# A change to a kernel

A Trainium2 kernel in Tile. Each change is traced through the code before it is run; then its result is given, and at the end why.

## The inputs

From the reference program:

~~~python
D_MODEL = 1024
BATCH = 1
SEQ = 1024
DEPTH = 1
MIX_WIDTH = D_MODEL
HEAD_DIM = 64
A_WIDTH = MIX_WIDTH // 2
B_WIDTH = MIX_WIDTH - A_WIDTH
A_GROUPS = A_WIDTH // HEAD_DIM
A_GROUP_DIM = A_WIDTH // A_GROUPS
B_HEADS = B_WIDTH // HEAD_DIM
CHUNK = 128
Q_BLOCK = 128
D_FF = ((8 * D_MODEL // 3 + 255) // 256) * 256
COL_A_U = 0
COL_A_V = COL_A_U + A_WIDTH
COL_B_Q = COL_A_V + A_WIDTH
COL_B_K = COL_B_Q + B_WIDTH
COL_B_V = COL_B_K + B_WIDTH
COL_B_F = COL_B_V + B_WIDTH
IN_COLS = COL_B_F + B_HEADS
RMS_EPS = 1e-6
LN_EPS = 1e-5
kernel_name = "hymba_gmlp_fox_hybrid_block"
_first_inputs = setup_inputs
_narrow_inputs = setup_inputs
~~~

The reference program's inputs, by name, type and shape:

~~~text
x: float32 [1, 1024, 1024]
pre_mix_gain: float32 [1, 1024]
w_in: float32 [1, 1024, 2568]
ln_v_gain: float32 [1, 512]
ln_v_bias: float32 [1, 512]
w_spatial: float32 [1, 8, 128, 128]
b_spatial: float32 [1, 8, 128]
b_forget: float32 [1, 8]
out_norm_a_gain: float32 [1, 512]
out_norm_b_gain: float32 [1, 512]
w_out: float32 [1, 1024, 1024]
post_mix_gain: float32 [1, 1024]
pre_ffn_gain: float32 [1, 1024]
w_ffn_in: float32 [1, 1024, 5632]
w_ffn_out: float32 [1, 2816, 1024]
post_ffn_gain: float32 [1, 1024]
~~~

## The kernel

This version passes the check below. Parts that the changes do not touch are left out, as marked.

~~~python
from contextlib import ExitStack
import concourse.bass as bass
import concourse.tile as tile
from concourse import mybir
from concourse._compat import with_exitstack
F32 = mybir.dt.float32
F32R = mybir.dt.float32r
AF = mybir.ActivationFunctionType
ALU = mybir.AluOpType
PSUM = bass.MemoryType.PSUM
P = 128
S = 1024
D = 1024
NT = S // P
KT = D // P
AW = 512
NH = 8
HD = 64
NPAIR = NH // 2
NG = 8
DFF = 2816
NF = DFF // P
RMS_EPS = 1e-6
LN_EPS = 1e-5
BIG = 3.0e38
CHUNKS = [1] + [2] * 9 + [3]
# ... lines 27 to 32 stand in the diff
    x = io["x"]
    def pool(name, side=None, space=None):
        kw = dict(name=name, bufs=1, reuse_waits="tile")
        if side is not None:
            kw["side"] = side
        if space is not None:
            kw["space"] = space
        return tc.tile_pool(**kw)
# ... lines 41 to 48 stand in the diff
        uid[0] += 1
        return const.tile([P, n], F32, tag=f"{tag}{n}", name=f"{tag}{n}_{uid[0]}", bufs=16 if n == 1 else 6)
    def stage(name):
        return const.tile([P, 1040], F32, tag="stage", name=name, bufs=3)
# ... lines 53 to 62 stand in the diff
        r = small()
        nc.gpsimd.tensor_tensor(out=r, in0=m, in1=mhalf, op=ALU.pow)
        return r
    def split(src, hi, lo, lo_eng=None):
        nc.scalar.copy(out=hi, in_=src)
        (lo_eng or nc.vector).tensor_tensor(out=lo, in0=src, in1=hi.bitcast(F32), op=ALU.subtract)
    def mm3(o, ah, al, bh, bl, first, last):
# ... lines 70 to 77 stand in the diff
            v = tp.rearrange("p (k t) -> p k t", t=P)
            split(v, hi[:, 4 * b:4 * b + 4, :], lo[:, 4 * b:4 * b + 4, :])
    def tok(t):
        return slice((t % 4) * P, (t % 4) * P + P)
    vs_cm = pool("vsp", side="right")
    vsp = vs_cm.__enter__()
    vs = [vsp.tile([P, NH, 2 * HD], F32R, tag=f"vs{t}", name=f"vs{t}") for t in range(NT)]
    ntp_cm = pool("ntp", side="right")
    ntp = ntp_cm.__enter__()
    nth = [ntp.tile([P, KT, 512], F32R, tag=f"nth{i}", name=f"nth{i}") for i in range(2)]
    ntl = [ntp.tile([P, KT, 512], F32R, tag=f"ntl{i}", name=f"ntl{i}") for i in range(2)]
    fp_cm = pool("fp", side="right")
    fp = fp_cm.__enter__()
    wp_cm = pool("wp")
    wp = wp_cm.__enter__()
    ap_cm = pool("apath")
    ap = ap_cm.__enter__()
    mixd = ap.tile([P, NT, AW], F32, tag="mixd", name="mixd")
    gv = ap.tile([P, AW], F32, tag="gv", name="gv")
    bv = ap.tile([P, AW], F32, tag="bv", name="bv")
    ga = ap.tile([P, AW], F32, tag="ga", name="ga")
# ... lines 99 to 101 left out
    xp_cm = pool("xp")
    xp = xp_cm.__enter__()
    def load_pair(src, width, name, k2, fine=False):
        raw = stage(f"raw_{name}_{k2}")[:, :2 * width].rearrange("p (a w) -> p a w", a=2)
        rows = src[k2 * 2 * P:(k2 + 1) * 2 * P, :].rearrange("(a p) w -> p a w", p=P)
        wh = wp.tile([P, 2, 520], F32R, tag="wch", name=f"wh_{name}_{k2}", bufs=WB)
        wl = wp.tile([P, 2, 520], F32R, tag="wcl", name=f"wl_{name}_{k2}", bufs=WB)
        if fine:
            for a in range(2):
                nc.sync.dma_start(out=raw[:, a, :], in_=rows[:, a, :])
                split(raw[:, a, :], wh[:, a, :width], wl[:, a, :width], nc.gpsimd if a else nc.vector)
        else:
            nc.sync.dma_start(out=raw, in_=rows)
            split(raw, wh[:, :, :width], wl[:, :, :width], nc.gpsimd if k2 % 2 else nc.vector)
        return [(wh[:, a, :], wl[:, a, :]) for a in range(2)]
# ... lines 117 to 159 stand in the diff
        if t + 2 < NT:
            xts[t + 2] = norm_load(t + 2)
        if t + 1 < NT:
# ... lines 163 to 172 stand in the diff
                nc.vector.tensor_tensor(out=fz[:, :, t], in0=o[:, 256:264], in1=bfb, op=ALU.add)
    xp_cm.__exit__(None, None, None)
    up_cm = pool("up")
    up = up_cm.__enter__()
    def ft(name):
        return fp.tile([P, NH * NT], F32, tag=name, name=name)
    z = fz.rearrange("p h t -> p (h t)")
    az, e, u1, d1, lf = ft("az"), ft("e"), ft("u1"), ft("d1"), ft("lf")
    ct = fp.tile([P, P], F32, tag="ct", name="ct")
    car = fp.tile([P, NH, NT], F32, tag="car", name="car")
    crow = fp.tile([P, P], F32, tag="crow", name="crow")
    def log_f():
        nc.vector.scalar_tensor_tensor(out=az, in0=z, scalar=-1.0, in1=z, op0=ALU.mult, op1=ALU.max)
        nc.scalar.activation(e, az, AF.Exp, scale=-1.0)
        nc.vector.tensor_scalar(out=u1, in0=e, scalar1=1.0, scalar2=None, op0=ALU.add)
        nc.scalar.activation(lf, u1, AF.Ln)
        nc.vector.tensor_scalar(out=d1, in0=u1, scalar1=-1.0, scalar2=None, op0=ALU.add)
        nc.vector.tensor_tensor(out=d1, in0=e, in1=d1, op=ALU.subtract)
        nc.vector.reciprocal(out=u1, in_=u1)
        nc.vector.tensor_tensor(out=d1, in0=d1, in1=u1, op=ALU.mult)
# ... lines 193 to 210 left out
    wv = load_chunk(io["w_av"], AW, "av")
    for dst, src in ((gv, "ln_v_gain"), (bv, "ln_v_bias"), (ga, "out_norm_a_gain")):
        nc.sync.dma_start(out=dst, in_=io[src].partition_broadcast(P))
    nc.sync.dma_start(out=bs, in_=io["b_spatial_t"])
    wsr = stage("wsr")[:, :NG * P].rearrange("p (g s) -> p g s", s=P)
    nc.sync.dma_start(out=wsr, in_=io["w_spatial_t"])
    nc.gpsimd.affine_select(out=wsr, in_=wsr, pattern=[[0, NG], [1, P]], base=0, channel_multiplier=-1,
                            compare_op=ALU.is_ge, fill=0.0)
    split(wsr, wsh, wsl, nc.gpsimd)
    log_f()
    vp = {}
    def gate_mix(j):
        vh, vl = vp[j]
        for b in range(4):
            o = bank("S", f"sg_{j}_{b}").rearrange("p (g c d) -> p g c d", c=4, d=HD)
            for g in range(2):
                gg = 2 * b + g
                cs = slice(gg * HD, (gg + 1) * HD)
                mm3(o[:, g], wsh[:, gg, :], wsl[:, gg, :], vh[:, :, cs], vl[:, :, cs], True, True)
            for g in range(2):
                gg = 2 * b + g
# ... lines 232 to 242 stand in the diff
        v = up.tile([P, AW], F32, tag="v", name=f"v_{t}", bufs=3)
        nc.scalar.activation(v, o, AF.Gelu)
        st = small(6, "bn")
        nc.vector.bn_stats(out=st, in_=v)
        mv = small(2, "mv")
        nc.vector.bn_aggr(out=mv, in_=st)
        r = rstd(mv[:, 1:2], 1.0, LN_EPS)
        nc.vector.scalar_tensor_tensor(out=v, in0=v, scalar=mv[:, 0:1], in1=gv, op0=ALU.subtract, op1=ALU.mult)
        nc.vector.scalar_tensor_tensor(out=v, in0=v, scalar=r, in1=bv, op0=ALU.mult, op1=ALU.add)
        if t % 4 == 0:
            vp[t // 4] = [up.tile([P, 4, AW], F32R, tag=f"v{s}", name=f"v{s}_{t}", bufs=1) for s in "hl"]
        vh, vl = vp[t // 4]
# ... lines 255 to 263 stand in the diff
        nc.scalar.activation(a, o, AF.Gelu)
        nc.vector.tensor_tensor(out=a, in0=a, in1=mixd[:, t, :], op=ALU.mult)
        ss = small()
        nc.scalar.activation(mixd[:, t, :], a, AF.Square, accum_out=ss)
        r = rstd(ss, AW, RMS_EPS)
        nc.vector.scalar_tensor_tensor(out=a, in0=a, scalar=r, in1=ga, op0=ALU.mult, op1=ALU.mult)
        nc.sync.dma_start(out=an_d[t * P:(t + 1) * P, :], in_=a)
    up_cm.__exit__(None, None, None)
    ap_cm.__exit__(None, None, None)
# ... lines 273 to 295 stand in the diff
            cbs[2 * p + h] = c
    def qk_steps(p):
        for h in range(2):
            qs[2 * p + h] = qk_tile("q", f"q_{p}_{h}", 4)
            k1s[2 * p + h] = qk_tile("k1", f"k1_{p}_{h}", 4)
        k2s[p] = qk_tile("k2", f"k2_{p}", 2)
        lo, hi = slice(0, HD), slice(HD, 2 * HD)
        for which in range(2):
            oo = [bank("mm", f"qk_{p}_{which}_{half}") for half in range(2)]
            for k in range(KT):
                w = qw[p, which, k // 2]
                for half in range(2):
                    mm3(oo[half], w[:, 0, k % 2, :], w[:, 1, k % 2, :], nth[half][:, k, :], ntl[half][:, k, :],
                        k == 0, k == KT - 1)
                    if k == KT - 1:
                        o = oo[half]
                        ts = slice(half * 512, half * 512 + 512)
                        if which == 0:
                            for h in range(2):
                                own, oth = (lo, hi) if h == 0 else (hi, lo)
                                qt = qs[2 * p + h]
                                nc.scalar.activation(qt[own, ts], o[own, :], AF.Copy, scale=-0.125)
                                nc.vector.scalar_tensor_tensor(out=qt[oth, ts], in0=o[own, :], scalar=-0.125,
                                                               in1=qt[own, ts].bitcast(F32), op0=ALU.mult,
                                                               op1=ALU.subtract)
                        else:
                            ka, kb = [k1s[2 * p + h][:, :].bitcast(F32) for h in range(2)]
                            split(o, k1s[2 * p][:, ts], k2s[p][:, ts])
                            nc.sync.dma_start(out=kb[lo, ts], in_=ka[hi, ts])
                            nc.sync.dma_start(out=kb[hi, ts], in_=ka[hi, ts])
                            nc.sync.dma_start(out=ka[hi, ts], in_=ka[lo, ts])
                    yield
            if p + 1 < NPAIR:
                qk_load(p + 1, which)
    class Block:
        def __init__(self, unit, i):
            self.u, self.i = unit, i
            self.n = (i + 1) * P
            self.nm = f"{unit.hh}_{i}"
        def prep(self):
            i, n, hh = self.i, self.n, self.u.hh
            self.sm = sm = at.tile([P, S], F32, tag="sm", name=f"sm_{self.nm}", bufs=SMB)
            nc.gpsimd.tensor_scalar(out=sm[:, :n], in0=cbs[hh][:, :n], scalar1=csq[:, hh * NT + i:hh * NT + i + 1],
                                    scalar2=1.0, op0=ALU.add, op1=ALU.mult)
            nc.gpsimd.affine_select(out=sm[:, i * P:n], in_=sm[:, i * P:n], pattern=[[-1, P]], base=0,
                                    channel_multiplier=1, compare_op=ALU.is_ge, fill=BIG)
        def scores(self):
            n, hh, sm = self.n, self.u.hh, self.sm
# ... lines 344 to 373 stand in the diff
                    pt = u.pt(j0 // 4)
                    jw = min(4, jn - j)
                    split(tp[:, j * P:(j + jw) * P].rearrange("p (j q) -> p j q", q=P), pt[0][:, :jw, qs_],
                          pt[1][:, :jw, qs_])
    class Unit:
        def __init__(self, p, m, h):
            self.p, self.m, self.h = p, m, h
            self.hh = 2 * p + h
            self.nm = f"{self.hh}_{m}"
            self.blocks = [Block(self, 2 * m), Block(self, 2 * m + 1)]
            self.pts = {}
        def pt(self, j4):
            if j4 not in self.pts:
                self.pts[j4] = [at.tile([P, 4, 2 * P], F32R, tag=f"pt{s}", name=f"pt{s}_{self.nm}_{j4}", bufs=PTB)
                                for s in "hl"]
            return self.pts[j4]
        def values(self):
            m, hh = self.m, self.hh
            o = bank("O", f"o_{self.nm}")
            for j in range(2 * m + 2):
                c0 = 0 if j <= 2 * m else P
                pth, ptl = [t[:, j % 4, c0:] for t in self.pt(j // 4)]
                if j == 0:
                    nc.tensor.matmul(o[:, :2 * P], vs[j][:, hh, :], pth, start=True, stop=False)
# ... lines 398 to 420 stand in the diff
                                  .rearrange("(r q) c -> q r c", q=P), in_=bt)
    wo_cm = pool("wo", side="right")
    woh, wol = [], []
    def load_wo(k):
        wo = wo_pool[0]
        raw = stage(f"woraw{k}")[:, :D]
# ... lines 427 to 461 stand in the diff
            order = [(3, 0), (0, 0), (3, 1), (0, 1), (2, 0), (1, 0), (2, 1), (1, 1)]
        else:
            order = [(0, 0), (3, 0), (0, 1), (3, 1), (1, 0), (2, 0), (1, 1), (2, 1)]
        units += [Unit(p, m, h) for m, h in order]
    blocks = [b for u in units for b in u.blocks]
    NB = len(blocks)
# ... lines 468 to 488 stand in the diff
        if n + 3 < NB:
            if (n + 3) % PB == 0 and n + 3 > 0:
                cb_load((n + 3) // PB)
# ... lines 492 to 545 stand in the diff
    n2p = n2_cm.__enter__()
    n2h = [n2p.tile([P, KT, 512], F32R, tag=f"n2h{i}", name=f"n2h{i}") for i in range(2)]
    n2l = [n2p.tile([P, KT, 512], F32R, tag=f"n2l{i}", name=f"n2l{i}") for i in range(2)]
    gu_cm = pool("gua")
    gu_pools = [gu_cm.__enter__()]
    mx_cm = pool("mix")
    mx = mx_cm.__enter__()
    gb = mx.tile([P, AW], F32, tag="gb", name="gb")
    junk = mx.tile([P, AW], F32, tag="junk", name="junk")
    gpm = mx.tile([P, D], F32, tag="gpm", name="gpm")
    gpf = mx.tile([P, D], F32, tag="gpf", name="gpf")
    nc.sync.dma_start(out=gpm, in_=io["post_mix_gain"].partition_broadcast(P))
    def vs_tile(slot, name):
# ... lines 559 to 585 stand in the diff
                                           op0=ALU.mult, op1=ALU.mult)
        nc.vector.tensor_tensor(out=xt, in0=xt, in1=tmp, op=ALU.add)
        nc.sync.dma_start(out=h_d[t * P:(t + 1) * P, :], in_=xt)
        s2 = small()
        nc.scalar.activation(tmp, xt, AF.Square, accum_out=s2)
        r = rstd(s2, D, RMS_EPS)
        nc.vector.scalar_tensor_tensor(out=tmp, in0=xt, scalar=r, in1=gpf, op0=ALU.mult, op1=ALU.mult)
        normed[t] = tmp
    def norm2_tr(t):
        transposed(lambda k: normed[t][:, k * P:(k + 1) * P], n2h[t // 4][:, :, tok(t)], n2l[t // 4][:, :, tok(t)],
                   f"n2{t}")
    gw = {}
    def gu_load(f):
        for which in range(2):
            raw = stage(f"graw_{f}_{which}")[:, :D].rearrange("p (k c) -> p k c", c=P)
            nc.sync.dma_start(out=raw, in_=io["w_gu"][which * NF + f])
            pl = gu_pools[f % 2]
            wh = pl.tile([P, KT, P], F32R, tag="gh", name=f"gh_{f}_{which}", bufs=2)
            wl = pl.tile([P, KT, P], F32R, tag="gl", name=f"gl_{f}_{which}", bufs=2)
            split(raw, wh, wl)
            gw[f, which] = (wh, wl)
    x_load(0)
    merge_start(2)
    nc.sync.dma_start(out=gb, in_=io["out_norm_b_gain"].partition_broadcast(P))
    nc.sync.dma_start(out=gpf, in_=io["pre_ffn_gain"].partition_broadcast(P))
    x_load(1)
# ... lines 612 to 625 stand in the diff
            norm2_tr(t - 1)
        if t == 4:
            gu_load(0)
    mx_cm.__exit__(None, None, None)
    wo_cm.__exit__(None, None, None)
    vs_cm.__exit__(None, None, None)
    ff_cm = pool("ffn")
# ... lines 633 to 638 stand in the diff
        for f in range(sum(CHUNKS[:c]), sum(CHUNKS[:c + 1])):
            if f > 0:
                gu_load(f)
            h_ = ff.tile([P, S], F32R, tag="fh", name=f"fh_{f}", bufs=3)
            l_ = ff.tile([P, S], F32R, tag="fl", name=f"fl_{f}", bufs=3)
# ... lines 644 to 651 stand in the diff
                if f == 0 and half == 0:
                    norm2_tr(NT - 1)
                s = ff.tile([P, 512], F32, tag="silu", name=f"silu_{f}_{half}", bufs=2)
                nc.scalar.activation(s, og, AF.Silu)
                fx = ff.tile([P, 512], F32, tag="fx", name=f"fx_{f}_{half}", bufs=2)
                nc.vector.tensor_tensor(out=fx, in0=ou, in1=s, op=ALU.mult)
                hs = slice(half * 512, half * 512 + 512)
                split(fx, h_[:, hs], l_[:, hs], nc.gpsimd)
            raw = stage(f"oraw_{f}")[:, :D]
            nc.sync.dma_start(out=raw, in_=io["w_ffn_out"][f * P:(f + 1) * P, :])
            wh = ff.tile([P, D], F32R, tag="oh", name=f"oh_{f}", bufs=3)
            wl = ff.tile([P, D], F32R, tag="ol", name=f"ol_{f}", bufs=3)
            split(raw, wh, wl)
            vh_.append(wh)
            vl_.append(wl)
        if c == 0:
            acc = [ff.tile([P, D], F32, tag=f"acc{t}", name=f"acc{t}") for t in range(NT)]
            gpo = ff.tile([P, D], F32, tag="gpo", name="gpo")
            nc.sync.dma_start(out=gpo, in_=io["post_ffn_gain"].partition_broadcast(P))
        for t in range(NT):
            ts = slice(t * P, (t + 1) * P)
            if c == NCH - 1:
# ... lines 674 to 680 stand in the diff
                for j in range(CHUNKS[c]):
                    mm3(o, fh[j][:, ts], fl[j][:, ts], vh_[j][:, cs], vl_[j][:, cs], j == 0, j == CHUNKS[c] - 1)
                if c == 0:
                    nc.scalar.copy(out=acc[t][:, cs], in_=o)
                else:
# ... lines 686 to 705 stand in the diff
def kernel(**inputs):
    import numpy as np
    import concourse.bacc as bacc
    from concourse.bass_utils import run_bass_kernel_spmd
    a = {k: np.asarray(v) for k, v in inputs.items()}
    w_in = a["w_in"][0]
    w_gu = a["w_ffn_in"][0]
    def tiles(w, n):
        return w.reshape(KT, P, n, P).transpose(2, 1, 0, 3)
    arrays = {
        "x": a["x"][0],
        "w_au": w_in[:, 0:512],
        "w_av": w_in[:, 512:1024],
        "w_qk": tiles(w_in[:, 1024:2048], 8),
        "w_bvf": w_in[:, 2048:2568],
        "w_spatial_t": a["w_spatial"][0].transpose(2, 0, 1),
        "b_spatial_t": a["b_spatial"][0].T,
        "w_out": a["w_out"][0],
        "w_gu": tiles(w_gu, 2 * NF),
# ... lines 725 to 731 left out
    io = {k[3:]: nc.dram_tensor(k, v.shape, mybir.dt.from_np(v.dtype), kind="ExternalInput").ap()
# ... lines 733 to 738 left out
~~~

## The check

Each version is built for the chip and then run in the instruction-level simulator with its race detector on. The run must end, and the outputs must be finite and agree with the reference within bounds. A version can fail by a data race, a semaphore race, a deadlock, NaN or inf, wrong values, a read of memory that it has not written, or a refusal by the build. The simulator fills memory that was never written with NaN and refuses most reads of bytes that still belong to an earlier tile. Tile gives a tile its slot at its first write; tiles of one tag take their slots in the order in which the code first writes them, while other ready work may be reordered; a deadlock over slots is found when the kernel is built.

## Change 1, to the kernel above

~~~diff
--- before.py
+++ after.py
@@ -27,6 +27,11 @@
 WB = 5
 SMB = 3
 PTB = 3
+FC = 2.0
+WOS = (0, 1, 2, 3, 6, 7, 8, 9)
+SA = 4
+SLOPE = 90
+LEAD = 10
 @with_exitstack
 def hybrid_block(ctx: ExitStack, tc: tile.TileContext, io: dict, out: bass.AP):
     nc = tc.nc
@@ -41,8 +46,13 @@
     const = ctx.enter_context(pool("const"))
     ps = ctx.enter_context(pool("ps", space=PSUM))
     dram = ctx.enter_context(pool("scr", space=bass.MemoryType.DRAM))
-    PSB = {"mm": 3, "S": 2, "T": 2, "O": 1}
+    PSB = {"mm": 2, "X": 1, "S": 2, "T": 2, "O": 1}
+    turn = {"mm3": 0, "T3": 0}
+    cycles = {"mm3": ("mm", "mm", "X"), "T3": ("T", "T", "X")}
     def bank(tag, name):
+        if tag in cycles:
+            turn[tag] += 1
+            tag = cycles[tag][turn[tag] % 3]
         return ps.tile([P, 512], F32, tag=tag, name=name, bufs=PSB[tag])
     uid = [0]
     def small(n=1, tag="st"):
@@ -53,10 +63,17 @@
     ident = const.tile([P, P], F32, tag="ident", name="ident")
     mhalf = const.tile([P, 1], F32, tag="mhalf", name="mhalf")
     csq = const.tile([P, NH * NT], F32, tag="csq", name="csq")
+    rsum = const.tile([P, NT, NH], F32, tag="rsum", name="rsum")
     an_d = dram.tile([S, AW], F32, tag="an_d", name="an_d")
     bo_d = dram.tile([S, AW], F32, tag="bo_d", name="bo_d")
     c_d = dram.tile([NH * NT, P], F32, tag="c_d", name="c_d")
     h_d = dram.tile([S, D], F32, tag="h_d", name="h_d")
+    def rstd2(ss):
+        m = small()
+        nc.vector.tensor_scalar(out=m, in0=ss[:, 0:1], scalar1=ss[:, 1:2], scalar2=RMS_EPS, op0=ALU.add, op1=ALU.add)
+        r = small()
+        nc.gpsimd.tensor_tensor(out=r, in0=m, in1=mhalf, op=ALU.pow)
+        return r
     def rstd(ss, n, eps):
         m = small()
         nc.vector.tensor_scalar(out=m, in0=ss, scalar1=1.0 / n, scalar2=eps, op0=ALU.mult, op1=ALU.add)
@@ -70,8 +87,8 @@
         nc.tensor.matmul(o, ah, bh, start=first, stop=False)
         nc.tensor.matmul(o, ah, bl, start=False, stop=False)
         nc.tensor.matmul(o, al, bh, start=False, stop=last)
-    def transposed(src, hi, lo, name):
-        for b in range(2):
+    def transposed(src, hi, lo, name, halves=(0, 1)):
+        for b in halves:
             tp = bank("T", f"tp_{name}_{b}")
             for j in range(4):
                 nc.tensor.transpose(tp[:, j * P:(j + 1) * P], src(4 * b + j), ident)
@@ -117,43 +134,53 @@
     def load_chunk(src, width, name):
         return [w for k2 in range(KT // 2) for w in load_pair(src, width, name, k2)]
     g1 = xp.tile([P, D], F32, tag="g1", name="g1")
+    spare = mixd.rearrange("p t c -> p (t c)")
     def norm_load(t):
         xt = xp.tile([P, D], F32, tag="x", name=f"x_{t}", bufs=2)
         nc.sync.dma_start(out=xt, in_=x[t * P:(t + 1) * P, :])
         return xt
-    def norm_scale(t, xt):
+    def norm_scale(t, xt, gain=None):
         ss = small()
-        junk = mixd.rearrange("p t c -> p (t c)")[:, (t % 2) * D:(t % 2 + 1) * D]
-        nc.scalar.activation(junk, xt, AF.Square, accum_out=ss)
+        nc.scalar.activation(spare[:, (t % 2) * D:(t % 2 + 1) * D], xt, AF.Square, accum_out=ss)
         r = rstd(ss, D, RMS_EPS)
-        nc.vector.scalar_tensor_tensor(out=xt, in0=xt, scalar=r, in1=g1, op0=ALU.mult, op1=ALU.mult)
+        for cs, g in gain or [(slice(0, D), g1)]:
+            nc.vector.scalar_tensor_tensor(out=xt[:, cs], in0=xt[:, cs], scalar=r, in1=g, op0=ALU.mult, op1=ALU.mult)
     def norm_tr(t, xt):
         transposed(lambda k: xt[:, k * P:(k + 1) * P], nth[t // 4][:, :, tok(t)], ntl[t // 4][:, :, tok(t)], f"n{t}")
-    def chunk_mm(o, w, t, c0, c1):
+    def chunk_steps(o, w, t, cs):
         for k in range(KT):
             wh, wl = w[k]
-            mm3(o, nth[t // 4][:, k, tok(t)], ntl[t // 4][:, k, tok(t)], wh[:, c0:c1], wl[:, c0:c1],
-                k == 0, k == KT - 1)
+            mm3(o, nth[t // 4][:, k, tok(t)], ntl[t // 4][:, k, tok(t)], wh[:, cs], wl[:, cs], k == 0, k == KT - 1)
+            yield
+    def chunk_mm(o, w, t):
+        for _ in chunk_steps(o, w, t, slice(0, AW)):
+            pass
+    g1_row = spare[0:1, 2 * D:3 * D]
+    nc.sync.dma_start(out=g1_row, in_=io["pre_mix_gain"].rearrange("(o d) -> o d", o=1))
     xts = {0: norm_load(0)}
-    nc.sync.dma_start(out=g1, in_=io["pre_mix_gain"].partition_broadcast(P))
+    ones = fp.tile([P, P], F32, tag="ones", name="ones")
+    nc.gpsimd.memset(ones, 1.0)
     nc.gpsimd.memset(mhalf, -0.5)
     nc.gpsimd.memset(ident, 1.0)
     nc.gpsimd.affine_select(out=ident, in_=ident, pattern=[[-1, P]], base=0, channel_multiplier=1,
                             compare_op=ALU.is_equal, fill=0.0)
-    norm_scale(0, xts[0])
-    wvf = load_pair(io["w_bvf"], 520, "bv", 0, True)
+    gain = []
+    for b in range(2):
+        cs = slice(b * 512, b * 512 + 512)
+        o = bank("S", f"g1_{b}")
+        nc.tensor.matmul(o, ones[0:1, :], g1_row[:, cs], start=True, stop=True)
+        gain.append((cs, o))
+    norm_scale(0, xts[0], gain)
+    norm_tr(0, xts[0])
+    wvf = [w for k2 in range(KT // 2) for w in load_pair(io["w_bvf"], 520, "bv", k2, True)]
+    for cs, o in gain:
+        nc.scalar.copy(out=g1[:, cs], in_=o)
     xts[1] = norm_load(1)
-    norm_tr(0, xts[0])
-    wvf += load_pair(io["w_bvf"], 520, "bv", 1, True)
-    wvf += load_pair(io["w_bvf"], 520, "bv", 2)
     norm_scale(1, xts[1])
-    wvf += load_pair(io["w_bvf"], 520, "bv", 3)
     fz = fp.tile([P, NH, NT], F32, tag="fz", name="fz")
     bfb = fp.tile([P, NH], F32, tag="bfb", name="bfb")
     nc.sync.dma_start(out=bfb, in_=io["b_forget"].partition_broadcast(P))
     tri = fp.tile([P, P], F32, tag="tri", name="tri")
-    ones = fp.tile([P, P], F32, tag="ones", name="ones")
-    nc.gpsimd.memset(ones, 1.0)
     nc.gpsimd.affine_select(out=tri, in_=ones, pattern=[[1, P]], base=0, channel_multiplier=-1,
                             compare_op=ALU.is_ge, fill=0.0)
     for t in range(NT):
@@ -163,10 +190,17 @@
             norm_tr(t + 1, xts[t + 1])
         if t + 2 < NT:
             norm_scale(t + 2, xts[t + 2])
+        oo = [bank("mm3", f"bv_{t}_{b}") for b in range(2)]
+        cols = (slice(0, 256), slice(256, 520))
+        parts = [chunk_steps(oo[b][:, :256 + 8 * b], wvf, t, cols[b]) for b in range(2)]
+        if t == 0:
+            for _ in range(KT):
+                for b in range(2):
+                    next(parts[b], None)
         for b in range(2):
-            o = bank("mm", f"bv_{t}_{b}")
-            w = 256 + 8 * b
-            chunk_mm(o[:, :w], wvf, t, 256 * b, 256 * b + w)
+            for _ in parts[b]:
+                pass
+            o = oo[b]
             hs = slice(4 * b, 4 * b + 4)
             split(o[:, :256].rearrange("p (h d) -> p h d", d=HD), vs[t][:, hs, :HD], vs[t][:, hs, HD:])
             if b == 1:
@@ -232,11 +266,11 @@
                 cs = slice(gg * HD, (gg + 1) * HD)
                 nc.scalar.activation(mixd[:, 4 * j:4 * j + 4, cs], o[:, g], AF.Identity, bias=bs[:, gg:gg + 1])
     for t in range(NT):
-        o = bank("mm", f"av_{t}")
-        chunk_mm(o, wv, t, 0, AW)
+        o = bank("mm3", f"av_{t}")
+        chunk_mm(o, wv, t)
         if t == 1:
             cum_sum()
-        if t == 2:
+        if t == 3:
             c_rows()
         if t == 4:
             gate_mix(0)
@@ -255,9 +289,23 @@
         split(v, vh[:, t % 4, :], vl[:, t % 4, :])
     fp_cm.__exit__(None, None, None)
     wu = load_chunk(io["w_au"], AW, "au")
+    q0_cm = pool("qk0", side="right")
+    q0 = q0_cm.__enter__()
+    qw, qraw = {}, [None]
+    def qk_raw(p, which):
+        raw = stage(f"qkraw_{p}_{which}")[:, :D].rearrange("p (k c) -> p k c", c=P)
+        nc.sync.dma_start(out=raw, in_=io["w_qk"][which * NPAIR + p])
+        return raw
+    def qk_split(raw, w, k2):
+        split(raw[:, 2 * k2:2 * k2 + 2, :], w[:, 0], w[:, 1], nc.gpsimd if k2 % 2 else nc.vector)
     for t in range(NT):
-        o = bank("mm", f"au_{t}")
-        chunk_mm(o, wu, t, 0, AW)
+        if t == 4:
+            qraw[0] = qk_raw(0, 0)
+            for k2 in range(2):
+                qw[0, 0, k2] = q0.tile([P, 2, 2, P], F32R, tag="qkw", name=f"qkw_0_0_{k2}", bufs=2)
+                qk_split(qraw[0], qw[0, 0, k2], k2)
+        o = bank("mm3", f"au_{t}")
+        chunk_mm(o, wu, t)
         if t == 0:
             gate_mix(1)
         a = up.tile([P, AW], F32, tag="v", name=f"u_{t}", bufs=3)
@@ -273,23 +321,25 @@
     wp_cm.__exit__(None, None, None)
     at_cm = pool("att")
     at = at_cm.__enter__()
-    qw, qs, k1s, k2s, cbs = {}, {}, {}, {}, {}
+    qs, k1s, k2s, cbs = {}, {}, {}, {}
     def qk_tile(tag, name, bufs):
         return at.tile([P, S], F32R, tag=tag, name=name, bufs=bufs)
     def cb_tile(name, dt=F32):
         return at.tile([P, S], dt, tag="cb", name=name, bufs=2)
     def osb_tile(name):
         return at.tile([P, 2 * P], F32, tag="osb", name=name, bufs=2)
-    def qk_load(p, which):
-        raw = stage(f"qkraw_{p}_{which}")[:, :D].rearrange("p (k c) -> p k c", c=P)
-        nc.sync.dma_start(out=raw, in_=io["w_qk"][which * NPAIR + p])
-        for k2 in range(KT // 2):
-            w = at.tile([P, 2, 2, P], F32R, tag="qkw", name=f"qkw_{p}_{which}_{k2}", bufs=4)
-            split(raw[:, 2 * k2:2 * k2 + 2, :], w[:, 0], w[:, 1], nc.gpsimd if k2 % 2 else nc.vector)
+    def qk_load(p, which, k2s_=range(KT // 2)):
+        if k2s_[0] != 2:
+            qraw[0] = qk_raw(p, which)
+        for k2 in k2s_:
+            w = (q0 if k2 < 2 else at).tile([P, 2, 2, P], F32R, tag="qkw", name=f"qkw_{p}_{which}_{k2}", bufs=2)
+            qk_split(qraw[0], w, k2)
             qw[p, which, k2] = w
+    cb0 = [cb_tile(f"cb_0_{h}") for h in range(2)]
+    osb0 = osb_tile("osb_first")
     def cb_load(p):
         for h in range(2):
-            c = cb_tile(f"cb_{p}_{h}")
+            c = cb_tile(f"cb_{p}_{h}") if p else cb0[h]
             g0 = (2 * p + h) * NT
             nc.sync.dma_start(out=c.rearrange("p (t n) -> p t n", n=P),
                               in_=c_d[g0:g0 + NT, :].rearrange("t n -> (t n)").partition_broadcast(P))
@@ -344,30 +394,26 @@
             own = slice(self.u.h * HD, self.u.h * HD + HD)
             ts = slice(self.i * P, n)
             np_ = (n + 511) // 512
-            mn = small(2, "mn")
+            m = BIG
             for j in range(np_):
                 ks = slice(j * 512, min(n, j * 512 + 512))
                 w = ks.stop - ks.start
                 o = bank("S", f"s_{self.nm}_{j}")
                 nc.tensor.matmul(o[:, :w], qs[hh][:, ts], k1s[hh][:, ks], start=True, stop=False)
                 nc.tensor.matmul(o[:, :w], qs[hh][own, ts], k2s[self.u.p][own, ks], start=False, stop=True)
-                nc.vector.tensor_tensor_reduce(out=sm[:, ks], in0=o[:, :w], in1=sm[:, ks], scale=1.0, scalar=BIG,
-                                               op0=ALU.add, op1=ALU.min, accum_out=mn[:, j:j + 1])
-            if np_ == 2:
-                m = small()
-                nc.vector.tensor_tensor(out=m, in0=mn[:, 0:1], in1=mn[:, 1:2], op=ALU.min)
-            else:
-                m = mn[:, 0:1]
+                least = small()
+                nc.vector.tensor_tensor_reduce(out=sm[:, ks], in0=o[:, :w], in1=sm[:, ks], scale=1.0, scalar=m,
+                                               op0=ALU.add, op1=ALU.min, accum_out=least)
+                m = least
             ssum = small()
             nc.scalar.activation(sm[:, :n], sm[:, :n], AF.Exp, bias=m, scale=-1.0, accum_out=ssum)
-            self.ri = small()
-            nc.vector.reciprocal(out=self.ri, in_=ssum)
+            nc.vector.reciprocal(out=rsum[:, self.i, hh:hh + 1], in_=ssum)
         def probs(self):
             i, u = self.i, self.u
             qs_ = slice((i % 2) * P, (i % 2) * P + P)
             for j0 in range(0, i + 1, 4):
                 jn = min(4, i + 1 - j0)
-                tp = bank("T", f"pt_{self.nm}_{j0}")
+                tp = bank("T3", f"pt_{self.nm}_{j0}")
                 for j in range(jn):
                     nc.tensor.transpose(tp[:, j * P:(j + 1) * P], self.sm[:, (j0 + j) * P:(j0 + j + 1) * P], ident)
                 for j in range(0, jn, 4):
@@ -398,23 +444,21 @@
                 nc.tensor.matmul(o[:HD, c0:2 * P], vs[j][:, hh, :HD], ptl, start=False, stop=False)
                 if j > 0:
                     nc.tensor.matmul(o[:, c0:2 * P], vs[j][:, hh, :], pth, start=False, stop=j == 2 * m + 1)
-            self.osb = osb_tile(f"osb_{self.nm}")
+            self.osb = osb_tile(f"osb_{self.nm}") if self is not units[0] else osb0
             nc.scalar.copy(out=self.osb, in_=o[:, :2 * P])
         def finish(self, bts):
             p, m, h = self.p, self.m, self.h
-            tp = bank("T", f"ot_{self.nm}")
+            tp = bank("T3", f"ot_{self.nm}")
             for r in range(2):
                 nc.tensor.transpose(tp[:, r * P:(r + 1) * P], self.osb[:, r * P:(r + 1) * P], ident)
             if (p, m) not in bts:
                 bts[p, m] = at.tile([P, 2, 2 * HD], F32, tag="bt", name=f"bt_{p}_{m}", bufs=3)
                 bts[p, m, "n"] = 0
             bt = bts[p, m]
-            for r in range(2):
-                ri = self.blocks[r].ri
-                dst = bt[:, r, h * HD:(h + 1) * HD]
-                nc.scalar.activation(dst, tp[:, r * P + HD:r * P + 2 * HD], AF.Copy, scale=ri)
-                nc.vector.scalar_tensor_tensor(out=dst, in0=tp[:, r * P:r * P + HD], scalar=ri, in1=dst,
-                                               op0=ALU.mult, op1=ALU.add)
+            tv = tp[:, :2 * P].rearrange("p (r c) -> p r c", r=2)
+            dst = bt[:, :, h * HD:(h + 1) * HD]
+            nc.scalar.copy(out=dst, in_=tv[:, :, HD:])
+            nc.vector.tensor_tensor(out=dst, in0=tv[:, :, :HD], in1=dst, op=ALU.add)
             bts[p, m, "n"] += 1
             if bts[p, m, "n"] == 2:
                 nc.sync.dma_start(out=bo_d[2 * m * P:(2 * m + 2) * P, 2 * p * HD:(2 * p + 2) * HD]
@@ -427,35 +471,38 @@
         nc.sync.dma_start(out=raw, in_=io["w_out"][k * P:(k + 1) * P, :])
         woh.append(wo.tile([P, D], F32R, tag=f"woh{k}", name=f"woh{k}"))
         wol.append(wo.tile([P, D], F32R, tag=f"wol{k}", name=f"wol{k}"))
-        for b in range(2):
-            cs = slice(b * 512, b * 512 + 512)
-            split(raw[:, cs], woh[k][:, cs], wol[k][:, cs], nc.gpsimd if b else nc.vector)
+        c0, c1 = slice(0, 512), slice(512, 1024)
+        split(raw[:, c0], woh[k][:, c0], wol[k][:, c0])
+        nc.scalar.copy(out=woh[k][:, c1], in_=raw[:, c1])
+        nc.gpsimd.tensor_tensor(out=wol[k][:, c1], in0=raw[:, c1], in1=woh[k][:, c1].bitcast(F32), op=ALU.subtract)
     merged = {}
-    def merge_load(t, tile_):
-        rows = slice(t * P, (t + 1) * P)
-        nc.sync.dma_start(out=tile_[:, :AW], in_=an_d[rows, :])
-        nc.sync.dma_start(out=tile_[:, AW:], in_=bo_d[rows, :])
-    def merge_norm(t, ab, mh, ml, gb, junk):
-        bt = ab[:, AW:]
+    def merge_a(t, a):
+        mh, ml = merged[t]
+        transposed(lambda k: a[:, k * P:(k + 1) * P], mh, ml, f"ma{t}", (0,))
+    def merge_norm(t, bt, gb, junk):
+        bv_ = bt.rearrange("p (h d) -> p h d", d=HD)
+        nc.gpsimd.tensor_tensor(out=bv_, in0=bv_, in1=rsum[:, t, :].unsqueeze(2).broadcast_to([P, NH, HD]), op=ALU.mult)
         ss = small()
         nc.scalar.activation(junk, bt, AF.Square, accum_out=ss)
         r = rstd(ss, AW, RMS_EPS)
         nc.vector.scalar_tensor_tensor(out=bt, in0=bt, scalar=r, in1=gb, op0=ALU.mult, op1=ALU.mult)
-        merged[t] = (mh, ml)
-    def merge_tr(t, ab):
+    def merge_b(t, bt):
         mh, ml = merged[t]
-        transposed(lambda k: ab[:, k * P:(k + 1) * P], mh, ml, f"m{t}")
+        transposed(lambda k: bt[:, (k - 4) * P:(k - 3) * P], mh, ml, f"mb{t}", (1,))
     mixo = {}
-    def mix_steps(t, tags):
+    def mix_part(t, dh, ks, tag):
         mh, ml = merged[t]
-        mixo[t] = []
-        for dh in range(2):
-            o = bank(tags[dh], f"mx_{t}_{dh}")
-            mixo[t].append(o)
-            cs = slice(dh * 512, dh * 512 + 512)
-            for k in range(KT):
-                mm3(o, mh[:, k, :], ml[:, k, :], woh[k][:, cs], wol[k][:, cs], k == 0, k == KT - 1)
-                yield
+        if ks[0] == 0:
+            mixo[t, dh] = bank(tag, f"mx_{t}_{dh}")
+        o = mixo[t, dh]
+        cs = slice(dh * 512, dh * 512 + 512)
+        for k in ks:
+            mm3(o, mh[:, k, :], ml[:, k, :], woh[k][:, cs], wol[k][:, cs], k == 0, k == KT - 1)
+            yield
+    KA, KB, KALL = range(0, 4), range(4, 8), range(8)
+    def mix_chain(parts):
+        for part in parts:
+            yield from mix_part(*part)
     units = []
     for p in range(NPAIR):
         if p < NPAIR - 1:
@@ -468,21 +515,27 @@
     PB = NB // NPAIR
     wo_pool = []
     bts = {}
-    qk_load(0, 0)
+    qk_load(0, 0, (2, 3))
     qk_load(0, 1)
     for _ in qk_steps(0):
         pass
     cb_load(0)
-    fill, done, total = iter(()), 0, 0
-    ab = {}
-    def pump(frac):
+    def qk_stream():
+        for p in range(1, NPAIR):
+            yield from qk_steps(p)
+    fill, done = qk_stream(), 0
+    def pump(upto):
         nonlocal done
-        while done < min(total, int(frac * total)):
+        while done < upto:
             next(fill, None)
             done += 1
-    cost = [b.i + 2.0 for b in blocks]
-    whole = sum(cost[:PB - 2])
+    QS = 4 * KT
+    cost = [b.i + FC for b in blocks]
     last = (NPAIR - 1) * PB
+    whole = sum(cost[:last])
+    def pace(m, part):
+        x = (sum(cost[:m]) + part * cost[m]) / whole
+        return min((NPAIR - 1) * QS, int(x * SLOPE + min(LEAD, 100 * x)))
     for n in range(-3, NB + 1):
         m = n + 2
         p, s = divmod(m, PB)
@@ -492,54 +545,60 @@
             blocks[n + 3].prep()
         if 0 <= m < NB:
             if s == 0:
-                for _ in fill:
-                    pass
-                done = 0
-                if p + 1 < NPAIR:
-                    fill, total = qk_steps(p + 1), 4 * KT
-                else:
-                    ntp_cm.__exit__(None, None, None)
-                    wo_pool.append(wo_cm.__enter__())
-                    fill, total = iter(()), 0
+                pump(p * QS)
+            if m == last:
+                q0_cm.__exit__(None, None, None)
+                ntp_cm.__exit__(None, None, None)
+                wo_pool.append(wo_cm.__enter__())
             blocks[m].scores()
         if last <= m:
             s = m - last
-            if s < 8:
-                load_wo(s)
+            if s in WOS:
+                load_wo(WOS.index(s))
+            if s == 0:
+                ab = qk_tile("k1", "ab", 4)[:, :].bitcast(F32)
+                ab2 = [ab[:, :AW], ab[:, AW:]]
+                for t in range(2):
+                    nc.sync.dma_start(out=ab2[t], in_=an_d[t * P:(t + 1) * P, :])
+                tiles = [qk_tile(*a)[:, :].rearrange("p (k t) -> p k t", t=P)
+                         for a in (("q", "mh_0", 4), ("q", "ml_0", 4), ("k1", "mh_1", 4), ("k2", "ml_1", 2))]
+                merged[0], merged[1] = tiles[:2], tiles[2:]
+                gbt, junk = [at.tile([P, 2, 2, P], F32R, tag="qkw", name=nm, bufs=2).rearrange("p a b c -> p (a b c)")
+                             .bitcast(F32) for nm in ("gb_att", "junk_att")]
+                nc.sync.dma_start(out=gbt, in_=io["out_norm_b_gain"].partition_broadcast(P))
+            if s in (2, 3):
+                merge_a(s - 2, ab2[s - 2])
+            if s == SA:
+                cycles["T3"] = ("T", "T", "T")
+                fill, done = mix_chain([(0, 0, KA, "mm"), (0, 1, KA, "mm"), (1, 0, KA, "X")]), 0
             if s == 9:
-                gbt = qk_tile("q", "gb_att", 4)[:, :].bitcast(F32)
-                nc.sync.dma_start(out=gbt[:, :AW], in_=io["out_norm_b_gain"].partition_broadcast(P))
                 for t in range(2):
-                    ab[t] = qk_tile("k1", f"ab_{t}", 4)[:, :].bitcast(F32)
-                    merge_load(t, ab[t])
-            def parts(tiles):
-                return [t[:, :].rearrange("p (k t) -> p k t", t=P) for t in tiles]
-            if s == 11:
-                merge_norm(0, ab[0], *parts([qk_tile("q", "mh_0", 4), qk_tile("k2", "ml_0", 2)]), gbt[:, :AW],
-                           gbt[:, AW:])
-            if s == 13:
-                merge_tr(0, ab[0])
-                fill, total, done = mix_steps(0, ("mm", "mm")), 2 * KT, 0
-            if s == 15:
-                merge_norm(1, ab[1], *parts([cb_tile("mh_1", F32R), cb_tile("ml_1", F32R)]), gbt[:, :AW],
-                           gbt[:, AW:])
-            if s == 17:
-                merge_tr(1, ab[1])
-            if s > 13:
-                pump((s - 13) / 5)
+                    nc.sync.dma_start(out=ab2[t], in_=bo_d[t * P:(t + 1) * P, :])
+            if s in (11, 12):
+                merge_norm(s - 11, ab2[s - 11], gbt, junk)
+            if s in (13, 14):
+                merge_b(s - 13, ab2[s - 13])
+            if s == 14:
+                for _ in fill:
+                    pass
+                fill, done = mix_chain([(0, 0, KB, None), (0, 1, KB, None), (1, 0, KB, None)]), 0
+            if SA <= s < 14:
+                pump((s - SA + 1) * 12 // (14 - SA))
+            if s >= 14:
+                pump((s - 13) * 12 // 5)
         elif m >= 0:
-            pump((sum(cost[p * PB:m]) + 0.5 * cost[m]) / whole)
+            pump(pace(m, 0.5))
         if 0 <= n + 1 < NB:
             blocks[n + 1].probs()
         if 0 <= m < last:
-            pump(sum(cost[p * PB:m + 1]) / whole)
+            pump(pace(m, 1.0))
         if n >= 0 and n % 2 == 1:
             units[n // 2].values()
         if n >= 2 and n % 2 == 0:
             units[n // 2 - 1].finish(bts)
     for _ in fill:
         pass
-    for _ in mix_steps(1, ("mm", "S")):
+    for _ in mix_part(1, 1, KALL, "S"):
         pass
     at_cm.__exit__(None, None, None)
     n2_cm = pool("n2p")
@@ -559,27 +618,24 @@
         return vsp.tile([P, NH, 2 * HD], F32R, tag=f"vs{slot}", name=name)
     def flat(t):
         return t.rearrange("p a b -> p (a b)").bitcast(F32)
-    xts = {}
+    xts, ab = {}, {}
     def merge_start(t):
-        ab[t] = flat(vs_tile(2 + t % 2, f"ab_{t}"))
-        merge_load(t, ab[t])
-    def merge(t):
-        k = 4 + 2 * (t % 2)
-        merge_norm(t, ab[t], vs_tile(k, f"mh_{t}")[:, :, :], vs_tile(k + 1, f"ml_{t}")[:, :, :], gb, junk)
+        a = ab[t] = flat(vs_tile(2 + t % 2, f"ab_{t}"))
+        rows = slice(t * P, (t + 1) * P)
+        nc.sync.dma_start(out=a[:, :AW], in_=an_d[rows, :])
+        nc.sync.dma_start(out=a[:, AW:], in_=bo_d[rows, :])
     def x_load(t):
         xts[t] = flat(vs_tile(t % 2, f"xt_{t}"))
         nc.sync.dma_start(out=xts[t], in_=x[t * P:(t + 1) * P, :])
     normed = {}
     def mix_tail(t):
-        oo, xt = mixo[t], xts[t]
+        oo, xt = [mixo[t, dh] for dh in range(2)], xts[t]
         tmp = stage(f"tmp_{t}")[:, :D]
         ss = small(2, "sq")
         for dh in range(2):
             cs = slice(dh * 512, dh * 512 + 512)
-            nc.scalar.activation(tmp[:, cs], oo[dh], AF.Square, accum_out=ss[:, dh:dh + 1])
-        s1 = small()
-        nc.vector.tensor_tensor(out=s1, in0=ss[:, 0:1], in1=ss[:, 1:2], op=ALU.add)
-        r = rstd(s1, D, RMS_EPS)
+            nc.scalar.activation(tmp[:, cs], oo[dh], AF.Square, scale=D ** -0.5, accum_out=ss[:, dh:dh + 1])
+        r = rstd2(ss)
         for dh in range(2):
             cs = slice(dh * 512, dh * 512 + 512)
             nc.vector.scalar_tensor_tensor(out=tmp[:, cs], in0=oo[dh], scalar=r, in1=gpm[:, cs],
@@ -612,14 +668,17 @@
     merge_start(3)
     for t in range(NT):
         if t >= 2:
-            for _ in mix_steps(t, ("mm", "S")):
+            for _ in mix_chain([(t, 0, KALL, "mm"), (t, 1, KALL, "S")]):
                 pass
         if t + 2 < NT:
-            merge(t + 2)
+            merge_norm(t + 2, ab[t + 2][:, AW:], gb, junk)
         mix_tail(t)
         if t + 2 < NT:
             x_load(t + 2)
-            merge_tr(t + 2, ab[t + 2])
+            k = 4 + 2 * (t % 2)
+            merged[t + 2] = (vs_tile(k, f"mh_{t + 2}"), vs_tile(k + 1, f"ml_{t + 2}"))
+            merge_a(t + 2, ab[t + 2])
+            merge_b(t + 2, ab[t + 2][:, AW:])
         if t + 4 < NT:
             merge_start(t + 4)
         if t >= 1:
@@ -633,6 +692,14 @@
     ff = ff_cm.__enter__()
     gu_pools.append(ff)
     NCH = len(CHUNKS)
+    tails = []
+    def ffn_tail(ts, ht, ss, y):
+        r = rstd2(ss)
+        for dh in range(2):
+            cs = slice(dh * 512, dh * 512 + 512)
+            nc.vector.scalar_tensor_tensor(out=ht[:, cs], in0=y[:, cs], scalar=r, in1=ht[:, cs],
+                                           op0=ALU.mult, op1=ALU.add)
+            nc.sync.dma_start(out=out[ts, cs], in_=ht[:, cs])
     acc = gpo = None
     for c in range(NCH):
         fh, fl, vh_, vl_ = [], [], [], []
@@ -644,8 +711,8 @@
             fh.append(h_)
             fl.append(l_)
             for half in range(2):
-                og = bank("mm", f"g_{f}_{half}")
-                ou = bank("mm", f"u_{f}_{half}")
+                og = bank("mm3", f"g_{f}_{half}")
+                ou = bank("mm3", f"u_{f}_{half}")
                 for o, (wh, wl) in ((og, gw[f, 0]), (ou, gw[f, 1])):
                     for k in range(KT):
                         mm3(o, wh[:, k, :], wl[:, k, :], n2h[half][:, k, :], n2l[half][:, k, :], k == 0, k == KT - 1)
@@ -674,7 +741,7 @@
                 ht = stage(f"ht_{t}")[:, :D]
                 nc.sync.dma_start(out=ht, in_=h_d[ts, :])
                 ss = small(2, "sq")
-                ys = []
+                y = gu_pools[0].tile([P, D], F32, tag="gh", name=f"y_{t}", bufs=2)
             for dh in range(2):
                 cs = slice(dh * 512, dh * 512 + 512)
                 o = bank("S", f"fo_{c}_{t}_{dh}")
@@ -686,20 +753,14 @@
                     nc.vector.tensor_tensor(out=acc[t][:, cs], in0=o, in1=acc[t][:, cs], op=ALU.add)
                 if c == NCH - 1:
                     s = ff.tile([P, 512], F32, tag="silu", name=f"sq_{t}_{dh}", bufs=2)
-                    nc.scalar.activation(s, acc[t][:, cs], AF.Square, accum_out=ss[:, dh:dh + 1])
-                    y = ff.tile([P, 512], F32, tag="fx", name=f"y_{t}_{dh}", bufs=2)
-                    eng = nc.vector if t == NT - 1 else nc.gpsimd
-                    eng.tensor_tensor(out=y, in0=acc[t][:, cs], in1=gpo[:, cs], op=ALU.mult)
-                    ys.append(y)
+                    nc.scalar.activation(s, acc[t][:, cs], AF.Square, scale=D ** -0.5, accum_out=ss[:, dh:dh + 1])
+                    eng = nc.vector if t == NT - 1 and dh == 1 else nc.gpsimd
+                    eng.tensor_tensor(out=y[:, cs], in0=acc[t][:, cs], in1=gpo[:, cs], op=ALU.mult)
             if c == NCH - 1:
-                s1 = small()
-                nc.vector.tensor_tensor(out=s1, in0=ss[:, 0:1], in1=ss[:, 1:2], op=ALU.add)
-                r = rstd(s1, D, RMS_EPS)
-                for dh in range(2):
-                    cs = slice(dh * 512, dh * 512 + 512)
-                    nc.vector.scalar_tensor_tensor(out=ht[:, cs], in0=ys[dh], scalar=r, in1=ht[:, cs],
-                                                   op0=ALU.mult, op1=ALU.add)
-                    nc.sync.dma_start(out=out[ts, cs], in_=ht[:, cs])
+                tails.append((ts, ht, ss, y))
+                if t > 0:
+                    ffn_tail(*tails[t - 1])
+    ffn_tail(*tails[NT - 1])
     ff_cm.__exit__(None, None, None)
     gu_cm.__exit__(None, None, None)
     n2_cm.__exit__(None, None, None)
~~~

### Trace

1. Hunks in order.
- New constants FC, WOS, SA, SLOPE, LEAD.
- PSB: mm 2, X 1, S 2, T 2, O 1; rotating tags mm3 and T3.
- New `rsum`, `rstd2`; `transposed` takes halves.
- Prologue: gain row goes to `spare[0:1]`, is broadcast by matmul into two S banks, and is copied to `g1` later; `chunk_steps` added.
- bv loop: two mm3 banks interleaved at t=0.
- av/au use mm3; `c_rows` moves to t=3.
- Pool `qk0` (right side) holds qkw for k2<2, bufs 2; `at` holds qkw for k2>=2, bufs 2; `cb0`, `osb0` declared early.
- Chained min in `scores`; reciprocals go to `rsum`; `finish` is unscaled.
- `load_wo` split rewritten; merge split into a, norm, b; `mix_part`.
- One continuous qk stream with `pace`; new tail schedule.
- `mix_tail` and `ffn_tail` use `rstd2`; `y` takes gua's "gh" tag; tails are delayed by one tile.

2. PSUM count: 2+1+2+2+1 = 8 banks. `rstd2`: (ss0+ss1)+eps, where Square with scale D^-0.5 gives x²/D. That equals the old mean.

3. Prologue. `g1_row` is columns 2048..3072 of `spare`; the junk Square uses 0..2048, so they are disjoint. The matmul has K=1, fp32, on partition 0, with `ones` memset earlier. The scale step reads xt from SBUF and one PSUM input, which the Trainium skill, PSUM page, allows for VectorE. The S banks are freed by the `g1` copies, and the next S user is `gate_mix`. `g1` is written before `norm_scale(1)`. All 8 wvf entries need 4 tiles of each tag against WB=5.

4. mm3 rotation: turn 1 gives mm, 2 gives X, 3 mm, 4 mm, 5 X. bv_0 is (mm, X), bv_1 is (mm, mm), bv_2 is (X, mm). Two X tiles are never paired. FFN og/ou follow the same pattern, and both are read only after both are written, so each pair has two slots.

5. Right-side pool stack: vsp, ntp, fp; fp exits; q0 enters; at `m == last` q0 then ntp exit, then wo enters. The order is LIFO.

6. qkw slots. For pair 0, which 0: k2 0,1 go in q0 and k2 2,3 in `at`, from `qraw[0]`. `k2s_[0] != 2` is false, so the raw tile is reused. No other stage tile is requested between au t=4 and there. `qk_load(0,1)` needs both slots of each pool, and these are released by the which-0 matmuls, which need only mm banks and nth/ntl. Its ACT copies wait, but Tile orders by readiness, and the passing code already had eight tiles on four slots. The total of four slots is unchanged.

7. Pace. NB=32, PB=8, last=24, QS=32. Pair cost is sum(i+2) over i=0..7, which is 44, so whole=132. At m=7, part 1: x=1/3, giving 30+10=40. At m=15 it gives 70, and at m=23 min(96,100)=96. The stream therefore runs up to 8 steps into the pair after next, that is k=0..3 of which 0. No q tile is created there, since `qk_steps(2)` declares tiles but first writes at k=7. The q writes of pair p+1 occur at stream steps 32(p)+15, 16, during pair p, when pair p-1 is finished; bufs 4 covers two pairs.

8. Is a generator resumed far enough? 32 nexts stop at the last yield of pair 1; next 33 issues `qk_load(2,1)` and enters pair 2. `pump(p*QS)` at s==0 guarantees that pair p's 32 steps exist before its scores. For p=3 no load follows the last yield, so 96 steps complete it. The yield follows the split and DMA code, so k1 is complete. The mm pair is held by qk alone in attention, because probs uses T/T/X.

9. `rsum[:, i, hh]` is written for all 8×8 blocks in `scores`. Reads: `merge_norm(0)` at s=11, i.e. n=33? Check the range: s = n+2-24, with n at most 32, so s is at most 10.

10. That bound conflicts with the passing code, which has branches at s=11, 13, 15 and 17 under the same `range(-3, NB + 1)`. The count in step 7 must be redone. `order` has 8 units per pair, each with 2 blocks, so PB=16, NB=64, last=48. Then s runs 0..18, and `(s-13)*12//5` reaches 12 at s=18. Pair cost is 88, whole=264, and the fractions at pair ends are unchanged: 40, 70, 96. Steps 7 and 8 stand with m=15, 31, 47.

11. q writes rechecked. Pair 2's q is written at stream steps 47, 48: 90x+10 ≥ 47 means x≈0.41, inside pair 1, when pair 0's scores are done. Pair 1's k2 is written at step 31, and pair 2's at step 63 (x≈0.59); bufs 2 holds. The slots suffice.

12. Last pair. Which `order` belongs to which pair: the unchanged `if p < NPAIR - 1` takes the first list, and the last pair takes (0,0),(3,0),(0,1),(3,1),... Units 24..31; (0,1) is unit 26, finished when n//2-1=26, so n=54, s=8. The `bo_d` rows 0..255 write is traced at s=8, and the read at s=9 follows it. `rsum[:,0:2,6:8]` is written at s=0,1,4,5, before s=11. `ab2` is reloaded at s=9 after `merge_a` read it at s=2,3, on the same tile.

13. Slots at s=0. k1 (4): pair 3 holds two, and `ab` and `mh_1` take pair 2's, released once scores m≤47 finish. q: `mh_0`, `ml_0` likewise. k2 (2): `ml_1` takes pair 2's slot. `at` qkw: `gbt` and `junk`, 512 floats each, take slots freed after pair 3's matmuls. `gbt` is first written by a DMA through an F32 bitcast; the earlier gbt and ab were handled this way too, and the dtypes match on both sides.

14. Is X stranded? From s=4 T3 is all T. The chain has 12 steps; the pump gives (s-3)*12//10: 1 at s=4, 12 at s=13. Step k of part (0,0) needs woh[k]; these load at s=0..3, so the lists are filled. `merged[0]` half 0 is written at s=2 and `merged[1]` at s=3. X is first written at step 9 (s=11), long after earlier X readers. KB starts at s=14, with woh 4..7 loaded at s=6..9 and `merge_b` done at s=13, 14. `WOS.index` keeps append order. `mix_part(1,1)` on S runs after the last scores.

15. Mix loop. Held banks: mm, mm (t=0), X, S (t=1). t=2 needs mm and S, traced after `mix_tail(0)` and `mix_tail(1)`. In the vs slots, `merged[t+2]` takes slot k, last read by the mix of tile t, already traced. `merge_a` reads `ab[:, :512]` and `merge_b` indexes k-4 correctly. `rsum` scaling on GpSimd uses SBUF operands with a broadcast, which is legal for that memory.

16. Chained min: `scalar=m` becomes a pointer as the initial accumulator value. The Trainium skill does not say whether this form is accepted. It carries the same role BIG had. "st1" has 16 slots, now with shorter lifetimes.

17. FFN tail. `y` in gua "gh", bufs 2, 4 KiB as before. The last chunk is f=19,20,21; f=20 uses gua, and its matmuls finish before the down projection. y_t needs y_{t-2}'s slot, freed by `ffn_tail(t-2)` in trip t-1. ht holds two live stage tiles of three, and "sq" has six slots.

18. `cb0` and `osb0` are still first written first in their tags. Space in attention: q0 adds 4 KiB on the right, `at` loses 4 KiB, and rsum adds 256 B. During au, q0's 4 KiB replaces fp. The total cannot be formed from the printed lines.

19. No certain fault was found. The riskiest access is the s=9 read of `bo_d`, closed by the write in `finish` at n=54, traced one step earlier. Residual risks are a build refusal on space or on the pointer scalar. The forecast is a pass.

Verdict before the run: it passes the check (chance of passing: 62 in 100).

### Result

The version passed the check.

## Why change 1 passed

A near version deadlocked:

~~~text
DeadlockException: Deadlock detected!
Tile mx_1_0_4389 (needed by I-4390, InstMatmult from kernel.py::87) is waiting for a slot of tag 'mm' of pool 'ps' (bufs=2); all of that tag's slots are held by mx_0_0_4070, mx_0_1_4249.
Tile xt_2_4745 (needed by I-4746, InstDMACopy from kernel.py::628) is waiting for a slot of tag 'vs0' of pool 'vsp' (bufs=1); all of that tag's slots are held by xt_0_4706.
Tile ab_4_4763 (needed by I-4764, InstDMACopy from kernel.py::624) is waiting for a slot of tag 'vs2' of pool 'vsp' (bufs=1); all of that tag's slots are held by ab_2_4708.
[cut]
~~~

From that version to this one:

~~~diff
--- before.py
+++ after.py
@@ -570,5 +570,6 @@
                 merge_a(s - 2, ab2[s - 2])
             if s == SA:
-                fill, done = mix_chain([(0, 0, KA, "mm"), (0, 1, KA, "mm"), (1, 0, KA, "mm")]), 0
+                cycles["T3"] = ("T", "T", "T")
+                fill, done = mix_chain([(0, 0, KA, "mm"), (0, 1, KA, "mm"), (1, 0, KA, "X")]), 0
             if s == 9:
                 for t in range(2):
~~~

The tightest place is the tail schedule. At `s == SA` three output-projection accumulators are scheduled: `mx_0_0`, `mx_0_1` and `mx_1_0`. Each keeps its bank through the KA and KB parts until `mix_tail` reads it, and that read is traced after `at_cm.__exit__`. The change cut `"mm"` to 2 slots, so the third accumulator needs another tag. `(1, 0, KA, "X")` gives it one.

The near version put all three on `"mm"`. Its message states the rule: a tile waits for a free slot of its tag, and `mx_1_0_4389` found both held by `mx_0_0_4070` and `mx_0_1_4249`. `xt_2_4745` waiting on `xt_0_4706` shows that `mix_tail(0)` never finished. The edge that closes the cycle is not in the printed part of the message. Likely `mix_tail(0)` needs `gpm` from pool `mix`, whose space follows `att`, and `att` still holds `mh_1` and `ml_1` for the blocked matmuls. Before the change, only tile 0 was mixed inside the attention loop, and `"mm"` had 3 slots.

`cycles["T3"] = ("T", "T", "T")` keeps later `probs` and `finish` transposes off the single X bank, which `mx_1_0` holds from s=11. A version with X but without that line was not run. The simulator pass settles nothing about the chip.

The trace in hindsight. Steps 14 and 15 decided it: T3 leaves X at s=4, and four held accumulators sit on mm, mm, X, S.

False steps:
- Step 7, "NB=32, PB=8, last=24" and "whole=132": the values are 64, 16, 48 and 264.
- Step 9, "s is at most 10": it is 18. Step 10 corrected both.
- Step 8, "The mm pair is held by qk alone in attention": this holds only while the qk stream runs. From s=4 of the last pair `mx_0_0` and `mx_0_1` take the two `"mm"` slots.
- Step 15, slot k "last read by the mix of tile t": for t=0,1 those slots hold the original `vs` tiles, read by `values`.

Step 3's "next S user is `gate_mix`" rested on left-out lines (`cum_sum`, `c_rows`). Step 19 named the `bo_d` read as riskiest; the near run points to the bank tags. The result settles that the build accepts the space and `scalar=m`.

To carry over. When a change lowers a PSUM tag's `bufs` or opens accumulations whose reader comes much later, list every tile held at once per tag and compare with `bufs`. Also check that any rotation sharing a borrowed tag stops using it before the long-held tile is first written.
